# A change to a kernel

A Trainium2 kernel in raw Bass. Each change is traced through the code before it is run; then its result is given, and at the end why.

## The inputs

From the reference program:

~~~python
D_MODEL = 1024
BATCH = 1
SEQ = 256
DEPTH = 2
M_HEADS = 4
M_HEAD_DIM = 64
M_WIDTH = M_HEADS * M_HEAD_DIM
A_HEADS = 8
A_HEAD_DIM = 64
A_WIDTH = A_HEADS * A_HEAD_DIM
S_GROUPS = 16
S_GROUP_DIM = 16
S_WIDTH = S_GROUPS * S_GROUP_DIM
S_STATE = 64
D_MIX = M_WIDTH + A_WIDTH + S_WIDTH
CONV_K = 4
M_CHUNK = 64
MOBA_BLOCK = 256
MOBA_TOPK = 3
MOBA_QCHUNK = 32
ROPE_THETA = 500000.0
ROPE_DIM = A_HEAD_DIM // 4
N_GROUPS = 4
EXPERTS_PER_GROUP = 8
N_EXPERTS = N_GROUPS * EXPERTS_PER_GROUP
EXPERT_TOPK = 2
D_EXPERT = 512
DISPATCH_BLOCK = 128
EPS = 1e-6
COL_SIZES = [M_WIDTH, M_WIDTH, M_WIDTH, M_WIDTH, M_HEADS, M_HEADS,
             A_WIDTH, A_WIDTH, A_WIDTH,
             S_WIDTH]
D_IN = int(sum(COL_SIZES))
COL_SPLITS = [int(c) for c in np.cumsum(COL_SIZES)[:-1]]
kernel_name = "hymba_style_mlstm_moba_s5_hmoe"
F32 = jnp.float32
~~~

The reference program's inputs, by name, type and shape:

~~~text
x: float32 [1, 256, 1024]
norm1_g: float32 [2, 1024]
w_in: float32 [2, 1024, 2824]
m_bias_i: float32 [2, 4]
m_bias_f: float32 [2, 4]
m_conv_w: float32 [2, 4, 512]
m_conv_b: float32 [2, 512]
m_out_g: float32 [2, 4, 64]
a_q_g: float32 [2, 64]
a_k_g: float32 [2, 64]
a_out_g: float32 [2, 8, 64]
s_a_re: float32 [2, 16, 64]
s_a_im: float32 [2, 16, 64]
s_b_re: float32 [2, 16, 64, 16]
s_b_im: float32 [2, 16, 64, 16]
s_c_re: float32 [2, 16, 16, 64]
s_c_im: float32 [2, 16, 16, 64]
s_d: float32 [2, 16, 16]
s_log_dt: float32 [2, 16]
s_glu_w: float32 [2, 256, 256]
s_glu_b: float32 [2, 256]
s_out_g: float32 [2, 16, 16]
w_out: float32 [2, 1024, 1024]
norm2_g: float32 [2, 1024]
r_group_w: float32 [2, 1024, 4]
r_group_b: float32 [2, 4]
r_expert_w: float32 [2, 1024, 32]
r_expert_b: float32 [2, 32]
e_w_gate: float32 [2, 32, 1024, 512]
e_w_up: float32 [2, 32, 1024, 512]
e_w_down: float32 [2, 32, 512, 1024]
~~~

## The kernel

This version passes the check below. Parts that the changes do not touch are left out, as marked.

~~~python
import math
from contextlib import ExitStack
from functools import partial
import numpy as np
import concourse.bass as bass
from concourse import mybir
L = 2
T = 256
D = 1024
P = 128
NT = T // P
KD = D // P
DIN = 2824
MH, AH, HD = 4, 8, 64
SG, SH, SS = 16, 16, 64
ST = SG * SS // P
NE, DE = 32, 512
KF = DE // P
UT = 32
PAIR = 2 * UT
NPAIR = NE // 2
MAXN = 32
Q = 4
NCH = T // Q
NQ = NCH + Q
NTILE = 11
TILE = 4096
GAP = 8
EPS = 1e-6
NEG = -1e30
MASKED = -2.0 ** 100
LARGE = 2.0 ** 63
TURN = 6.283185
ROUND = 12582912.0
GRID = 3072.0
# ... lines 36 to 39 left out
ALU = mybir.AluOpType
ACT = mybir.ActivationFunctionType
X = mybir.AxisListType.X
C_IDENT = 0
C_MQK = 128
C_BEFORE = 256
C_ONES = 384
C_BLK = 512
C_CMASK = 640
C_T = 768
C_TT = C_T + PAIR + 1
C_COS = C_TT + NQ
C_SIN = C_COS + NT * 8
C_GID = C_SIN + NT * 8
C_P = C_GID + NE
C_EPS = C_P + 1
C_MHALF = C_EPS + 1
NC = C_MHALF + 2
C_SEL = NC
R_CW, R_CB, R_MG, R_AG, R_SG, R_SD, R_GB, R_LR, R_LI, R_DT = 0, 16, 20, 22, 26, 28, 30, 32, 40, 48
NR = 56
def halves(a):
    bits = np.ascontiguousarray(a.astype(np.float32)).view(np.uint32)
    assert not (bits & 0xffff).any()
    return (bits[:, 0::2] >> 16 | bits[:, 1::2]).astype(np.uint32).view(np.float32)
def constants():
    c = np.zeros((P, NC + MH * P), np.float32)
# ... lines 67 to 82 left out
    for h in range(MH):
        c[h, C_SEL + P * h:C_SEL + P * h + P] = 1
    c[:, C_GID:C_GID + NE] = np.arange(NE) // 8
    c[:, C_P] = p
    c[:, C_EPS] = EPS
    c[:, C_MHALF:C_MHALF + 2] = -0.5
    return c
def build(nc, out, consts, x, norm1_g, w_in, m_bias_i, m_bias_f, m_conv_w, m_conv_b, m_out_g, a_q_g, a_k_g, a_out_g,
          s_a_re, s_a_im, s_b_re, s_b_im, s_c_re, s_c_im, s_d, s_log_dt, s_glu_w, s_glu_b, s_out_g, w_out, norm2_g,
          r_group_w, r_group_b, r_expert_w, r_expert_b, e_w_gate, e_w_up, e_w_down):
    with ExitStack() as ctx:
        def sb(name, shape, dt=F32):
            return ctx.enter_context(nc.sbuf_tensor(name, shape, dt))
        def sem(name):
            return ctx.enter_context(nc.semaphore(name))
        flat = sb("ring", [P, NTILE * TILE + GAP + 2 * T])
        def tile(t, o=0, n=TILE):
            a = TILE * t + (GAP if t == NTILE - 1 else 0) + o
            return flat[:, a:a + n]
        def over(t, o, shape):
            n = math.prod(shape)
            names = " ".join(f"x{i}" for i in range(len(shape)))
            sizes = {f"x{i}": n for i, n in enumerate(shape)}
            return tile(t, o, n).rearrange(f"p ({names}) -> p {names}", **sizes)
        cst = sb("cst", [P, NC])
        xres = sb("xres", [P, NT, D])
        xs = over(7, 0, (NT, D))
        hT = sb("hT", [P, KD, T])
        late = NTILE * TILE + GAP
        mixT = flat[:, late - 6 * T:late + 2 * T].rearrange("p (k t) -> p k t", k=KD)
        small = sb("small", [P, 330])
# ... lines 114 to 145 left out
        probT = over(0, 1024, (2, 512))
        vm = flat[:, TILE * (NTILE - 1):TILE * (NTILE - 1) + NT * MH * (HD + 1)]
        v65 = vm[:, :].rearrange("p (j h d) -> p j h d", j=NT, h=MH)
        so = over(10, 512, (NT, T))
# ... lines 150 to 152 left out
        bT = mixT[:, :, :].rearrange("p k t -> p (k t)").rearrange("p (r i n) -> p r i n", r=2, i=ST)
        ctl = sb("ctl", [1, 2 + 2 * NPAIR], I32)
        past = sb("past", [1, 2])
        idx = sb("idx", [P, 2, NT, 8], U32)
# ... lines 157 to 165 left out
        Y = work[:, 512:1024]
# ... lines 167 to 175 left out
        rt = so[:, :, :].rearrange("p j n -> p (j n)")
        rv = vm[:, 0:512]
        PS = ctx.enter_context(nc.psum_tensor("PS", [P, 8, 512], F32))
        ident = cst[:, C_IDENT:C_IDENT + P]
        ones = cst[:, C_ONES:C_ONES + P]
        eps = cst[:, C_EPS:C_EPS + 1]
        s_cst = sem("constants_in")
        s_x = sem("x_in")
        s_gain = sem("gains_in")
        s_par = [sem(f"{k}_in") for k in ("rows", "s5_and_head_weights", "router_weights", "glu_weights_and_selectors")]
        NPAR = (10, 8, 4, 2)
        s_win = [sem(f"w_in_{c}") for c in range(6)]
        s_wo = sem("w_out_in")
        s_tile = [sem(f"expert_tile_in_{t}") for t in range(NTILE)]
        s_pj = sem("projected")
        s_xad = sem("residual_added")
        s_xca = sem("residual_copied_by_scalar")
        s_xcv = sem("residual_copied_by_vector")
        s_half = [sem(f"last_down_half_in_{u}") for u in range(2)]
        s_rs = sem("row_scales")
        s_dg = sem("row_scales_diagonal")
        s_rsp = sem("row_scales_spread")
        s_rsb = sem("row_scales_by_feature")
        s_xT = sem("xs_turned")
        s_hTv = sem("hT_by_vector")
        s_hTa = sem("hT_by_scalar")
        s_dr = sem("log_steps_spread")
        s_pcp = sem("columns_turned")
        s_pc = sem("columns_ready")
        s_cm = sem("C_masked")
        s_cTp = sem("C_turned")
        s_cT = sem("CT_ready")
        s_bb = sem("B_discrete")
        s_bTp = sem("B_turned")
        s_bT = sem("BT_ready")
        s_dt = sem("steps_exponent")
        s_lr = sem("decay_exponents")
# ... lines 213 to 305 left out
        s_dd = sem("pair_down_product")
        s_used = (s_gd, s_ud, s_dd)
        s_hw = sem("pair_weighted_hits")
        s_eg = sem("pair_gate_exp")
# ... lines 310 to 316 left out
        def sc(o, n=ST):
            return small[:, o:o + n]
        ss, rs, nrs = sc(0, 2), sc(2, 2), sc(4, 2)
        phih, phil, dtc, fr, fi, den, t0, t1 = (sc(16 + 8 * i) for i in range(8))
# ... lines 321 to 359 left out
        C_NP, C_PASS = 1, 1 + NPAIR
        c_tot, c_p0 = ctl[0:1, 0:1], ctl[0:1, C_PASS:C_PASS + 1]
        x_v = x.rearrange("b (j p) d -> p (b j) d", p=P)
        out_v = out.rearrange("b (j p) d -> p (b j) d", p=P)
        win_v = w_in.rearrange("l (p k) n -> l p k n", k=KD)
        wo_v = w_out.rearrange("l (k p) n -> l p k n", p=P)
        we_v = [w.rearrange("l e (p k) f -> (l e) p (k f)", p=P) for w in (e_w_gate, e_w_up, e_w_down)]
        CH = [[(2568, 256), (1024, 8)], [(1032, 512)], [(1544, 512)], [(2056, 512)], [(0, 512)], [(512, 512)]]
        def wchunk(c):
            w = sum(n for _, n in CH[c])
            t = (8, 9, 0, 1, 2, 3)[c]
            return tile(t, 0, KD * w).rearrange("p (k n) -> p k n", k=KD)
        wout = flat[:, 8 * TILE:10 * TILE].rearrange("p (k n) -> p k n", k=KD)
        NLOAD = 3 * NE
        def expert_of(n):
            return 2 * (n // 6) + n % 2
        def kind_of(n):
            return n % 6 // 2
        def arrivals(l, n):
            t = n % NTILE
            return t, 16 * (l * len(range(t, NLOAD, NTILE)) + n // NTILE + 1)
        def at(ap, l):
            return ap[bass.ds(l, 1)]
        block = ctx.enter_context(nc.Block())
        def wait_apart(eng, s, value):
            if isinstance(value, int):
                eng.wait_ge(s, value)
                return
            value = eng.to_reg(value)
            eng.wait_ge(s_cst, 16)
            eng.wait_ge(s, value)
        QK_BANK = (6, 7, 6, 7)
        OUT_BANK = (2, 7, 3, 5)
        def unit(u):
            if u < 2:
                return 0, P, range(u, AH, 2)
            h0 = (0, 4, 1, 5)[u - 2]
            return 1, T, range(h0, h0 + 3, 2)
        def xads(n, j):
            return 4 * (n // 2) + 2 * j + 2
        def wait_rows(eng, n, j):
            if n == 0:
                eng.wait_ge(s_x, 16)
            elif n % 2:
                eng.wait_ge(s_xad, xads(n, j))
            else:
                eng.wait_ge((s_xca, s_xcv)[j], n)
        def load_small(eng, l, groups=(0, 1, 2)):
            n = [0, 0, 0, 0]
            def par(dst, src, g=0):
                n[g] += 1
                if g in groups:
                    eng.dma_start(dst, src).then_inc(s_par[g], 16)
            def row(r, src, k):
                par(rows[r:r + k, :], src)
            row(R_LR, at(s_a_re, l).rearrange("l (i a) s -> (l i) (a s)", a=2), ST)
            row(R_LI, at(s_a_im, l).rearrange("l (i a) s -> (l i) (a s)", a=2), ST)
            par(ldt[:, 0:2], at(s_log_dt, l).rearrange("l (i a) -> (l i) a", a=2))
            row(R_CW, at(m_conv_w, l).rearrange("l j (c p) -> (l j c) p", p=P), 16)
            row(R_CB, at(m_conv_b, l).rearrange("l (c p) -> (l c) p", p=P), 4)
            row(R_MG, at(m_out_g, l).rearrange("l (c h) d -> (l c) (h d)", h=2), 2)
            row(R_AG, at(a_out_g, l).rearrange("l (c h) d -> (l c) (h d)", h=2), 4)
            row(R_SG, at(s_out_g, l).rearrange("l (c h) d -> (l c) (h d)", h=8), 2)
            row(R_SD, at(s_d, l).rearrange("l (c h) d -> (l c) (h d)", h=8), 2)
            row(R_GB, at(s_glu_b, l).rearrange("l (c p) -> (l c) p", p=P), 2)
            par(bi[:, 0:1], at(m_bias_i, l).rearrange("l h -> h l"), 1)
            par(bi[:, 1:2], at(m_bias_f, l).rearrange("l h -> h l"), 1)
            for r, (b, c) in enumerate(((s_b_re, s_c_re), (s_b_im, s_c_im))):
                par(cmat[:, r], at(c, l).rearrange("l (c g) h s -> (l g h) c s", c=2), 1)
                par(bmat[:, r], at(b, l).rearrange("l (i a) s h -> (l a s) i h", a=2), 1)
            par(qkg[:, 0, :], at(a_q_g, l).broadcast_to([P, HD]), 1)
            par(qkg[:, 1, :], at(a_k_g, l).broadcast_to([P, HD]), 1)
            par(gluw[:, :, :], at(s_glu_w, l).rearrange("l (c p) n -> (l p) c n", p=P), 3)
            par(sel[0:MH, :, :].rearrange("p h n -> p (h n)"), consts[0:MH, C_SEL:C_SEL + MH * P], 3)
            par(rw[:, :, 0:4], at(r_group_w, l).rearrange("l (p k) n -> (l p) k n", k=KD), 2)
            par(rw[:, :, 4:36], at(r_expert_w, l).rearrange("l (p k) n -> (l p) k n", k=KD), 2)
            par(rb[:, 0:4], at(r_group_b, l).broadcast_to([P, 4]), 2)
            par(rb[:, 4:36], at(r_expert_b, l).broadcast_to([P, NE]), 2)
            assert tuple(n) == NPAR, n
        def parameters(eng, g, l):
            eng.wait_ge(s_par[g], 16 * NPAR[g] * (l + 1))
        @block.sync
        def _(sp):
            def load_matrix(l, n):
                t = n % NTILE
                sp.dma_start(tile(t), we_v[kind_of(n)][l * NE + expert_of(n)]).then_inc(s_tile[t], 16)
            def load_chunk(c, l):
                a = 0
                for c0, n in CH[c]:
                    sp.dma_start(wchunk(c)[:, :, a:a + n], at(win_v, l)[0, :, :, c0:c0 + n]).then_inc(s_win[c], 16)
                    a += n
            for c in range(6):
                load_chunk(c, 0)
            load_small(sp, 0, (3,))
            def layer(l, last):
                sp.wait_ge(s_uT, l + 1)
                for k in range(Q):
                    for m in range(4):
                        sp.dma_start(u4[32 * k:32 * k + 32, m::4, :], uT[32 * m:32 * m + 32, :, Q - 1 - k, :]).then_inc(s_u4, 16)
                sp.wait_ge(s_pj, 12 * l + 4)
                sp.dma_start(wout, at(wo_v, l)[0]).then_inc(s_wo, 16)
                for n in range(3):
                    sp.wait_ge(s_pj, 12 * l + (8 + 2 * n))
                    load_matrix(l, 1 + n)
                sp.wait_ge(s_z, l + 1)
                sp.wait_ge(s_pv, 6 * l + 6)
                sp.wait_ge(s_on, 2 * l + 2)
                load_matrix(l, 0)
                sp.wait_ge(s_onT, 2 * l + 2)
                load_matrix(l, 6)
                sp.wait_ge(s_mixm, l + 1)
                load_matrix(l, 4)
                load_matrix(l, 5)
                sp.wait_ge(s_np, MH * l + MH)
                load_matrix(l, 7)
                sp.wait_ge(s_op, 4 * l + 4)
                load_matrix(l, 8)
                load_matrix(l, 9)
                wait_apart(sp, s_ctl, l + 1)
                load_matrix(l, 10)
                if not last:
                    load_small(sp, l + 1, (0,))
                def tile_free(n):
                    m = n - NTILE
                    if m % 2 == 0:
                        c = C_PASS + 1 + m // 6
                        done = sp.value_load(ctl[0:1, c:c + 1], min_val=1, max_val=L * MAXN)
                        wait_apart(sp, s_used[kind_of(m)], done)
                for n in range(NTILE, NLOAD):
                    tile_free(n)
                    if n < NLOAD - 2:
                        load_matrix(l, n)
                for half in range(2):
                    for n in range(NLOAD - 2, NLOAD):
                        sp.dma_start(tile(n % NTILE, 2048 * half, 2048),
                                     we_v[kind_of(n)][l * NE + expert_of(n), :, 2048 * half:2048 * half + 2048]
                                     ).then_inc(s_tile[n % NTILE] if half else s_half[n % 2], 16)
                if not last:
                    for c, n in enumerate((96, 97, 99, 100, 101, 102)):
                        tile_free(n)
                        load_chunk(c, l + 1)
                    load_small(sp, l + 1, (3,))
            for l in range(L):
                layer(l, l == L - 1)
            for h in range(2):
                for j in range(NT):
                    sp.wait_ge((s_xca, s_xcv)[j], 2 * (L - 1) + h + 1)
                    c = slice(512 * h, 512 * h + 512)
                    sp.dma_start(out_v[:, j, c], xres[:, j, c]).then_inc(s_out, 16)
            sp.wait_ge(s_out, 16 * 4)
        @block.gpsimd
        def _(pool):
            load_small(pool, 0, (1, 2))
            for l in range(L):
                if l:
                    pool.wait_ge(s_moe, 4 * l)
                pool.memset(v65[:, :, :, HD], 1.0).then_inc(s_zr, 1)
                pool.memset(bb[:, :, :, :, :], 0.0).then_inc(s_zr, 1)
                pool.memset(taps, 0.0).then_inc(s_zr, 1)
                if l + 1 < L:
                    pool.wait_ge(s_ctl, l + 1)
                    load_small(pool, l + 1, (1, 2))
        @block.scalar
        def _(act):
            def rows_gathered(gath, gs, n):
                act.wait_ge(gath, n + 1)
                act.copy(rows_g, PS[:, 0, :]).then_inc(gs, 1)
            def one_pass(n):
                act.wait_ge(s_gd, n + 1)
                act.activation(es, PS[:, 1, 0:256], ACT.Exp, scale=-1.0).then_inc(s_eg, 1)
                rows_gathered(s_gath, s_gs, n)
                act.wait_ge(s_hps, n + 1)
                act.copy(hTe.rearrange("p c s -> p (c s)"), PS[:, 2, 256:512]).then_inc(s_hte, 1)
                act.wait_ge(s_dd, n + 1)
                act.copy(Y, PS[:, 3, :]).then_inc(s_ys, 1)
# ... lines 535 to 553 left out
            def log_term(out_, in_):
                act.activation(out_, in_, ACT.Abs)
                act.drain()
                act.activation(out_, out_, ACT.Exp, scale=-1.0)
                act.drain()
                return act.activation(out_, out_, ACT.Ln, bias=1.0)
            act.dma_start(cst[:, :], consts[:, 0:NC]).then_inc(s_cst, 16)
            act.dma_start(xres[:, :, :], x_v).then_inc(s_x, 16)
# ... lines 562 to 567 left out
            for l in range(L):
# ... lines 569 to 593 left out
                def qk_out(a, j):
                    n = 2 * a + j
                    act.wait_ge(s_pj, 12 * l + (3 + n))
                    bank = PS[:, (2, 3, 0, 1)[n], :]
                    act.activation(qk[:, j, a, :], bank, ACT.Copy, scale=rs[:, j:j + 1])
                    if a:
                        act.wait_ge(s_qn, 4 * l + (j + 1))
                    act.activation(sqr[:, j, :], bank, ACT.Square, scale=rs[:, j:j + 1]).then_inc(s_aq, 1)
                def rms(out_, in_, w):
                    act.activation(out_, in_, ACT.Ln, bias=eps, scale=1.0 / w)
                    act.drain()
                    return act.activation(out_, out_, ACT.Exp, scale=-0.5)
                def qkT_out(n):
                    a, j = n // 2, n % 2
                    act.wait_ge(s_qTp, 4 * l + (n + 1))
                    act.copy(qkT[:, a, :, P * j:P * j + P],
                             PS[:, QK_BANK[n], :].rearrange("p (c t) -> p c t", c=4)).then_inc(s_qT, 1)
                def av_out(j):
                    act.wait_ge(s_pj, 12 * l + (7 + j))
                    act.activation(av[:, j, :], PS[:, 2 + j, :], ACT.Copy, scale=rs[:, j:j + 1]).then_inc(s_av, 1)
                def vo_out(j):
                    act.wait_ge(s_pj, 12 * l + (11 + j))
                    act.activation(v65[:, j, :, 0:HD], PS[:, j, 0:256].rearrange("p (h d) -> p h d", h=MH), ACT.Copy,
                                   scale=rs[:, j:j + 1]).then_inc(s_vm, 1)
                    act.activation(so[:, j, :], PS[:, j, 256:512], ACT.Exp, scale=nrs[:, j:j + 1]).then_inc(s_oe, 1)
                def softmax_exp(u):
                    j, w, hs = unit(u)
                    act.wait_ge(s_mx, 6 * l + (u + 1))
                    if u >= 2:
                        act.wait_ge(s_pTp, 6 * l + (u - 1))
                    for i, h in enumerate(hs):
                        last = act.activation(prob[:, u % 2, w * i:w * i + w], PS[:, 6 + u % 2, w * i:w * i + w], ACT.Exp,
                                              bias=amx[:, j, h:h + 1], scale=qsc[:, j, h:h + 1],
                                              accum_out=ars[:, j, h:h + 1])
                    last.then_inc(s_pr, 1)
                def rms_heads(j):
                    act.wait_ge(s_osq, 2 * l + (j + 1))
                    rms(oss[:, j, :], oss[:, j, :], HD).then_inc(s_ors, 1)
                def decay_exp(h):
                    act.wait_ge(s_dp, MH * l + (h + 1))
                    if h >= 2:
                        act.wait_ge(s_pm, MH * l + (h - 1))
                    act.activation(dec[:, h % 2, 0:256], PS[:, 6, 0:256], ACT.Exp, bias=aT[:, 0, 0, h:h + 1])
                    act.activation(dec[:, h % 2, 256:384], PS[:, 6, 256:384], ACT.Exp,
                                   bias=aT[:, 1, 0, h:h + 1]).then_inc(s_de, 1)
                def sigmoid(ready, e, l):
                    act.wait_ge(ready, l + 1)
                    act.activation(e, e, ACT.Ln, bias=1.0)
                    act.drain()
                    return act.activation(e, e, ACT.Exp, scale=-1.0)
                qk_out(0, 0)
                qk_out(0, 1)
# ... lines 646 to 658 left out
                for m in range(4):
                    r = slice(32 * m, 32 * m + 32)
                    last = act.copy(taps[r, :, :, r], PS[r, 6, 0:256].rearrange("p (a k h) -> p a k h", a=2, k=Q))
                last.then_inc(s_tap, 1)
# ... lines 663 to 710 left out
                wait_apart(act, s_ctl, l + 1)
                total = act.value_load(c_tot, min_val=NPAIR, max_val=MAXN - 1)
                p0 = act.value_load(c_p0, min_val=0, max_val=(L - 1) * (MAXN - 1))
                with act.Fori(0, total) as q:
                    one_pass(p0 + q)
# ... lines 716 to 720 left out
        def _(dve):
            V = nc.vector
# ... lines 723 to 726 left out
            def bcast(ap, n):
                return ap.unsqueeze(len(ap.shape)).broadcast_to(list(ap.shape) + [n])
            def norm_rows(l, gi):
                n = 2 * l + gi
                dve.wait_ge(s_gain, 32 * L)
                for j in range(NT):
                    dve.wait_ge(s_xT, 4 * n + 2 * j + 1)
                    V.tensor_tensor(hT[:, 0:4, P * j:P * j + P], PS[:, 2 * j, :].rearrange("p (k t) -> p k t", k=4),
                                    bcast(gT[:, l, gi, 0:4], P), ALU.mult).then_inc(s_hTv, 1)
            def rows_turned(l, turned, xte, n):
                dve.wait_ge(turned, n + 1)
                V.tensor_tensor(xTe, PS[:, 0, :].rearrange("p (k s) -> p k s", k=KD), bcast(gT[:, l, 1, :], PAIR),
                                ALU.mult).then_inc(xte, 1)
            iota = cst[:, C_T:C_T + PAIR]
            def row_hits(ready, slots, place):
                for j in range(NT):
                    for a in range(2):
                        V.tensor_scalar(hit3[:, a, j, :], slots, place[:, a, j:j + 1], rs[:, j:j + 1], ALU.is_equal,
                                        ALU.mult)
                V.drain()
                V.tensor_tensor(hit, hit3[:, 0], hit3[:, 1], ALU.add).then_inc(ready, 1)
            def hits(ready):
                row_hits(ready, iota, sh)
                V.tensor_scalar(sh, sh, -float(PAIR), None, ALU.add)
                V.drain()
            def one_pass(l, n):
                for j in range(NT):
                    for a in range(2):
                        V.tensor_scalar(hit2[:, a, j, :], iota, sw[:, a, j:j + 1], wgt[:, j, a:a + 1], ALU.is_equal,
                                        ALU.mult)
                V.drain()
                for h in range(2):
                    last = V.tensor_tensor(hitw[:, :, h, :], hit2[:, 0], hit2[:, 1], ALU.add)
                last.then_inc(s_hw, 1)
                V.tensor_scalar(sw, sw, -float(PAIR), None, ALU.add)
                hits(s_hit)
                dve.wait_ge(s_eg, n + 1)
                V.tensor_scalar(es, es, 1.0, None, ALU.add)
                V.drain()
                V.reciprocal(es, es)
                V.drain()
                V.tensor_tensor(es, es, PS[:, 1, 0:256], ALU.mult)
                V.drain()
                dve.wait_ge(s_ud, n + 1)
                V.tensor_tensor(hx, es, PS[:, 2, 0:256], ALU.mult).then_inc(s_h, 1)
                dve.wait_ge(s_wt, n + 1)
                V.tensor_copy(hitT.rearrange("p j t -> p (j t)"), PS[:, 1, 256:512]).then_inc(s_wpt, 1)
                rows_turned(l, s_rT, s_xte, n)
            dve.wait_ge(s_cst, 16)
            dve.wait_ge(s_x, 16)
            for l in range(L):
# ... lines 778 to 908 left out
                def squares(n):
                    a, j = n // 2, n % 2
                    dve.wait_ge(s_aq, 4 * l + (n + 1))
                    V.tensor_reduce(qss[:, j, a, :], sqr[:, j, :].rearrange("p (h d) -> p h d", h=AH), X,
                                    ALU.add).then_inc(s_qn, 1)
# ... lines 914 to 998 left out
                def maxima(u):
                    j, w, hs = unit(u)
                    h = slice(hs.start, hs.stop, 2)
                    m = amx[:, j, h]
                    dve.wait_ge(s_as, 6 * l + (u + 1))
                    V.tensor_reduce(m, PS[:, 6 + u % 2, :].rearrange("p (h k) -> p h k", k=w), X, ALU.max)
                    V.drain()
                    V.scalar_tensor_tensor(m, m, -1.0, qsc[:, j, h], ALU.mult, ALU.mult).then_inc(s_mx, 1)
                def turned(u):
                    dve.wait_ge(s_pTp, 6 * l + (u + 1))
                    if u >= 2:
                        dve.wait_ge(s_pv, 6 * l + (u - 1))
                    V.tensor_copy(probT[:, u % 2, :], PS[:, 5, :]).then_inc(s_pT, 1)
                def heads(j):
                    dve.wait_ge(s_pv, 6 * l + (2 if j == 0 else 6))
                    dve.wait_ge(s_pr, 6 * l + (2 if j == 0 else 6))
                    V.reciprocal(ars[:, j, :], ars[:, j, :])
                    V.drain()
                    o = qk[:, j, 0, :].rearrange("p (h d) -> p h d", h=AH)
                    V.tensor_tensor(o, PS[:, 2 + j, :].rearrange("p (h d) -> p h d", h=AH), bcast(ars[:, j, :], HD), ALU.mult)
                    V.drain()
                    V.tensor_tensor(osq, qk[:, j, 0, :], qk[:, j, 0, :], ALU.mult)
                    V.drain()
                    V.tensor_reduce(oss[:, j, :], osq.rearrange("p (h d) -> p h d", h=AH), X,
                                    ALU.add).then_inc(s_osq, 1)
                def scaled(j):
                    dve.wait_ge(s_ors, 2 * l + (j + 1))
                    o = qk[:, j, 0, :].rearrange("p (h d) -> p h d", h=AH)
                    V.tensor_tensor(o, o, bcast(oss[:, j, :], HD), ALU.mult).then_inc(s_on, 1)
                def m_weights(h):
                    dve.wait_ge(s_de, MH * l + (h + 1))
                    dve.wait_ge(s_sp, MH * l + (h + 1))
                    if h >= 1:
                        dve.wait_ge(s_np, MH * l + h)
                    V.scalar_tensor_tensor(pm, PS[:, 4, 0:384], 0.125, dec[:, h % 2, :], ALU.mult,
                                           ALU.mult).then_inc(s_pm, 1)
# ... lines 1035 to 1072 left out
                def heads_turned(j):
                    dve.wait_ge(s_onT, 2 * l + (j + 1))
                    V.tensor_tensor(mixT[:, 2:6, P * j:P * j + P],
                                    PS[:, (4, 5)[j], :].rearrange("p (c t) -> p c t", c=4),
                                    bcast(pc[:, R_AG:R_AG + 4], P), ALU.mult).then_inc(s_mixa, 1)
# ... lines 1078 to 1123 left out
                for n in range(4):
                    j, h = n // 2, n % 2
                    dve.wait_ge(s_op, 4 * l + (n + 1))
                    r = slice(512 * h, 512 * h + 512)
                    V.tensor_tensor(xres[:, j, r], xres[:, j, r], PS[:, OUT_BANK[n], :], ALU.add).then_inc(s_xad, 1)
                V.drain()
# ... lines 1130 to 1148 left out
                V.drain()
                gid = cst[:, C_GID:C_GID + NE].unsqueeze(1).broadcast_to([P, NT, NE])
                V.tensor_tensor(elp, gid, gsel.broadcast_to([P, NT, NE]), ALU.not_equal)
                V.drain()
                V.scalar_tensor_tensor(elp, elp, NEG, lg[:, :, 4:36], ALU.mult, ALU.add)
# ... lines 1154 to 1165 left out
                V.reciprocal(pgs, pgs)
                iota_e = cst[:, C_T:C_T + NE].unsqueeze(1).broadcast_to([P, NT, NE])
                for a in range(2):
                    V.tensor_tensor(mk[:, a], iota_e, eid[:, :, a:a + 1].broadcast_to([P, NT, NE]), ALU.is_equal)
                V.drain()
                V.tensor_tensor(mks, mk[:, 0], mk[:, 1], ALU.add).then_inc(s_mk, 1)
# ... lines 1172 to 1206 left out
                V.drain()
                V.tensor_tensor_scan(pend, cst[:, C_ONES:C_ONES + NPAIR], npass, 0.0, ALU.mult, ALU.add)
                V.scalar_tensor_tensor(rnk, fr32, float(UT), rnk, ALU.mult, ALU.add)
                V.drain()
# ... lines 1211 to 1214 left out
                V.drain()
                V.tensor_tensor(rnk, rnk, rv[:, 160:192].unsqueeze(1).broadcast_to([P, NT, NE]), ALU.add)
                V.drain()
                for a in range(2):
# ... lines 1219 to 1226 left out
                V.tensor_copy(c_p0, past[:, 0:1])
                V.tensor_copy(c_tot, pend[0:1, NPAIR - 1:NPAIR])
                V.tensor_copy(ctl[:, C_NP:C_NP + NPAIR], npass[0:1, :])
                V.drain()
                V.tensor_copy(past[:, 0:1], upr[:, NPAIR - 1:NPAIR])
                V.tensor_copy(ctl[:, C_PASS + 1:C_PASS + 1 + NPAIR], upr).then_inc(s_ctl, 1)
                wait_apart(dve, s_ctl, l + 1)
                total = dve.value_load(c_tot, min_val=NPAIR, max_val=MAXN - 1)
                p0 = dve.value_load(c_p0, min_val=0, max_val=(L - 1) * (MAXN - 1))
                rows_turned(l, s_rT0, s_xte0, l)
                with dve.Fori(0, total) as q:
# ... lines 1238 to 1243 left out
        def _(pe):
            def turn_xs(l, gi, meanwhile=lambda: None):
                n = 2 * l + gi
                for j in range(NT):
                    wait_rows(pe, n, j)
                    if n and n % 2 == 0:
                        pe.wait_ge(s_xcv, n - 1)
                    for k in range(KD):
                        last = pe.transpose(PS[:, 2 * j + k // 4, P * (k % 4):P * (k % 4) + P], xres[:, j, k::KD], ident)
                        if k % 4 == 3:
                            last.then_inc(s_xT, 1)
            def turned_xs(l, gi, j):
                n = 2 * l + gi
                pe.wait_ge(s_hTv, 2 * n + j + 1)
                pe.wait_ge(s_hTa, 2 * n + j + 1)
            def gather(ready):
                for j in range(NT):
                    for h in range(2):
                        last = pe.matmul(PS[64 * h:64 * h + 64, 0, :], hit[:, j, :], xres[:, j, 512 * h:512 * h + 512],
                                         start=j == 0, stop=j == NT - 1)
                last.then_inc(ready, 1)
            def turn_gathered(ready):
                for k in range(KD):
                    for h in range(2):
                        r = slice(64 * h, 64 * h + 64)
                        last = pe.matmul(PS[r, 0, PAIR * k:PAIR * k + PAIR], rows_g[r, k::KD], ident[r, r], start=True,
                                         stop=True)
                last.then_inc(ready, 1)
            def combine(n):
                pe.wait_ge(s_ys, n + 1)
                for h in range(2):
                    for j in range(NT):
                        r = slice(64 * h, 64 * h + 64)
                        pe.matmul(PS[:, 4 + 2 * j + h, :], hitT[r, j, :], Y[r, :], start=False, stop=False)
            def combine_last(n):
                pe.wait_ge(s_ys, n + 1)
                for h in range(2):
                    for j in range(NT):
                        r = slice(64 * h, 64 * h + 64)
                        pe.matmul(PS[:, 4 + 2 * j + h, :], hitT[r, j, :], Y[r, :], start=False,
                                  stop=True).then_inc(s_moe, 1)
            def one_pass(l, n, i):
                last_pair = i == NPAIR - 1
                def weights(kind):
                    for u in range(2):
                        t, count = arrivals(l, 6 * i + 2 * kind + u)
                        pe.wait_ge(s_tile[t], count)
                        yield tile(t)
                def in_product(kind, bank):
                    w = [t.rearrange("p (k n c) -> p k n c", k=KD, c=KF) for t in weights(kind)]
                    for k in range(KD):
                        for h in range(2):
                            for u in range(2):
                                o = 64 * h + UT * u
                                last = pe.matmul(PS[o:o + UT, bank, 0:256], xTe[:, k, UT * u:UT * u + UT],
                                                 w[u][:, k, :, 2 * h:2 * h + 2], start=k == 0, stop=k == KD - 1)
                    last.then_inc(s_used[kind], 1)
                pe.wait_ge(s_xte0, l + 1)
                pe.wait_ge(s_xte, n + 1)
                in_product(0, 1)
                combine(n)
                in_product(1, 2)
                pe.wait_ge(s_hit, n + 1)
                gather(s_gath)
                pe.wait_ge(s_h, n + 1)
                for c in range(2):
                    last = pe.transpose(PS[:, 2, T + P * c:T + P * c + P], hx[:, c::2], ident)
                last.then_inc(s_hps, 1)
                pe.wait_ge(s_hw, n + 1)
                for j in range(NT):
                    last = pe.transpose(PS[:, 1, T + P * j:T + P * j + P],
                                        hitw[:, j, :, :].rearrange("p h s -> p (h s)"), ident)
                last.then_inc(s_wt, 1)
                wait_apart(pe, s_gs, n + 1)
                turn_gathered(s_rT)
                if last_pair:
                    for u in range(2):
                        pe.wait_ge(s_half[u], 16 * l + 16)
                    w = [tile((NLOAD - 2 + u) % NTILE).rearrange("p (k n) -> p k n", k=KF) for u in range(2)]
                else:
                    w = [t.rearrange("p (k n) -> p k n", k=KF) for t in weights(2)]
                pe.wait_ge(s_hte, n + 1)
                for c in range(KF):
                    if last_pair and c == 2:
                        for t in weights(2):
                            pass
                    for h in range(2):
                        for u in range(2):
                            o = 64 * h + UT * u
                            hc = 64 * (c // 2) + UT * u
                            last = pe.matmul(PS[o:o + UT, 3, :], hTe[:, c % 2, hc:hc + UT],
                                             w[u][:, c, 512 * h:512 * h + 512], start=c == 0, stop=c == KF - 1)
                last.then_inc(s_dd, 1)
                pe.wait_ge(s_wpt, n + 1)
            pe.sem_inc(s_ys, 1)
            pe.sem_inc(s_xte, 1)
            pe.wait_ge(s_cst, 16)
            for l in range(L):
                turn_xs(l, 0)
                parameters(pe, 0, l)
                pe.transpose(PS[:, 7, 0:R_DT], rows[:, :], ident[0:R_DT, 0:R_DT])
                pe.wait_ge(s_dr, l + 1)
                pe.transpose(PS[:, 7, R_DT:NR], ldts, ident[0:ST, 0:ST]).then_inc(s_pcp, 1)
                turned_xs(l, 0, 0)
                turned_xs(l, 0, 1)
                def by_feature(bank, half, c, col):
                    for k in range(KD):
                        last = pe.matmul(PS[:, bank, T * half:T * half + T], wchunk(c)[:, k, col:col + P], hT[:, k, :],
                                         start=k == 0, stop=k == KD - 1)
                    return last
                def by_token(j, bank, c, ks=range(KD)):
                    for k in ks:
                        last = pe.matmul(PS[:, bank, :], hT[:, k, P * j:P * j + P], wchunk(c)[:, k, 0:512],
                                         start=k == 0, stop=k == KD - 1)
                    return last
                pe.wait_ge(s_win[0], 32 * l + 32)
                by_feature(0, 0, 0, 0)
# ... lines 1361 to 1417 left out
                def turn_qk(n):
                    a, j = n // 2, n % 2
                    pe.wait_ge(s_qkn, 4 * l + (n + 1))
                    if n == 0:
                        pe.wait_ge(s_tap, l + 1)
                    elif n == 1:
                        pe.wait_ge(s_gT, l + 1)
                    else:
                        pe.wait_ge(s_qT, 4 * l + (n - 1))
                    for c in range(4):
                        last = pe.transpose(PS[:, QK_BANK[n], P * c:P * c + P], qk[:, j, a, P * c:P * c + P], ident)
                    last.then_inc(s_qTp, 1)
# ... lines 1430 to 1456 left out
                def decay(h):
                    if h:
                        pe.wait_ge(s_de, MH * l + h)
                    else:
                        pe.wait_ge(s_pr, 6 * l + 5)
                    for o, t0_, n in ((0, 0, T), (T, P, P)):
                        pe.matmul(PS[:, 6, o:o + n], sel[0:MH, h, :],
                                  gr[5][:, t0_:t0_ + n], start=True, stop=False)
                        last = pe.matmul(PS[:, 6, o:o + P], mask, one16, start=False, stop=True)
                    last.then_inc(s_dp, 1)
                def score(h):
                    if h == 0:
                        pe.wait_ge(s_qkm, l + 1)
                        pe.wait_ge(s_mixa, 2 * l + 1)
                    r = slice(64 * (h % 2), 64 * (h % 2) + 64)
                    for o, s0, t0_, n in ((0, 0, 0, T), (T, P, P, P)):
                        last = pe.matmul(PS[:, 4, o:o + n], qkm[r, 2 + h // 2, s0:s0 + P],
                                         qkm[r, h // 2, t0_:t0_ + n], start=True, stop=True)
                    last.then_inc(s_sp, 1)
                def vo_part(n):
                    j = n // 2
                    if n == 0:
                        pe.wait_ge(s_win[5], 16 * l + 16)
                    if n % 2 == 0:
                        pe.wait_ge(s_cv, 2 * l + (j + 1))
                    last = by_token(j, j, 5, range(4 * (n % 2), 4 * (n % 2) + 4))
                    if n % 2 == 1:
                        last.then_inc(s_pj, 1)
                def m_values(h):
                    if h == 0:
                        pe.wait_ge(s_oe, 2 * l + 2)
                    pe.wait_ge(s_pm, MH * l + (h + 1))
                    w = HD + 1
                    pe.matmul(PS[:, 0, w * h:w * h + w], pm[:, 0:P], v65[:, 0, h, :], start=True, stop=True)
                    pe.matmul(PS[:, 1, w * h:w * h + w], pm[:, P:T], v65[:, 0, h, :], start=True, stop=False)
                    pe.matmul(PS[:, 1, w * h:w * h + w], pm[:, T:T + P], v65[:, 1, h, :], start=False,
                              stop=True).then_inc(s_np, 1)
                def scores(u):
                    j, w, hs = unit(u)
                    if u >= 2:
                        pe.wait_ge(s_pr, 6 * l + (u - 1))
                    else:
                        pe.wait_ge(s_qT, 4 * l + 4)
                    for i, h in enumerate(hs):
                        r = slice(64 * (h % 2), 64 * (h % 2) + 64)
                        pe.matmul(PS[:, 6 + u % 2, w * i:w * i + w], qkT[r, 0, h // 2, P * j:P * j + P],
                                  qkT[r, 1, h // 2, 0:w], start=True, stop=False)
                        last = pe.matmul(PS[:, 6 + u % 2, w * i + w - P:w * i + w], one16, mask, start=False, stop=True)
                    last.then_inc(s_as, 1)
                def turn_probs(u):
                    pe.wait_ge(s_pr, 6 * l + (u + 1))
                    if u == 0:
                        pe.wait_ge(s_ge, l + 1)
                    else:
                        pe.wait_ge(s_pT, 6 * l + u)
                    for i in range(4):
                        last = pe.transpose(PS[:, 5, P * i:P * i + P], prob[:, u % 2, P * i:P * i + P], ident)
                    last.then_inc(s_pTp, 1)
                def values(u):
                    j, w, hs = unit(u)
                    pe.wait_ge(s_pT, 6 * l + (u + 1))
                    for i, h in enumerate(hs):
                        for k in range(w // P):
                            last = pe.matmul(PS[:, 2 + j, HD * h:HD * h + HD], probT[:, u % 2, w * i + P * k:w * i + P * k + P],
                                             av[:, k, HD * h:HD * h + HD], start=k == 0, stop=k == w // P - 1)
                    last.then_inc(s_pv, 1)
# ... lines 1523 to 1547 left out
                def turn_heads(j):
                    pe.wait_ge(s_on, 2 * l + (j + 1))
                    if j == 0:
                        pe.wait_ge(s_glx, l + 1)
                    for c in range(4):
                        last = pe.transpose(PS[:, (4, 5)[j], P * c:P * c + P], qk[:, j, 0, P * c:P * c + P], ident)
                    last.then_inc(s_onT, 1)
                def out_part(n, ks):
                    j, h = n // 2, n % 2
                    if 2 in ks:
                        pe.wait_ge(s_mixa, 2 * l + (j + 1))
                    if 6 in ks:
                        pe.wait_ge(s_mixs, l + 1)
                    for k in ks:
                        last = pe.matmul(PS[:, OUT_BANK[n], :], mixT[:, k, P * j:P * j + P],
                                         wout[:, k, 512 * h:512 * h + 512], start=k == 2, stop=k == 1)
                    return last
                decay(0)
                values(3)
# ... lines 1567 to 1603 left out
                def busy(n):
                    for k in range(n):
                        pe.matmul(PS[:, 4 + 2 * (k % 2), :], ident, cst[:, 0:512], start=True, stop=True)
# ... lines 1607 to 1617 left out
                bef = cst[:, C_BEFORE:C_BEFORE + P]
                pe.matmul(PS[:, 1, 0:NE], bef, mks[:, 0, :], start=True, stop=True)
                pe.matmul(PS[:, 1, NE:2 * NE], ones, mks[:, 0, :], start=True, stop=False)
                pe.matmul(PS[:, 1, NE:2 * NE], bef, mks[:, 1, :], start=False, stop=True)
                pe.matmul(PS[:, 1, 2 * NE:3 * NE], ones, mks[:, 0, :], start=True, stop=False)
                pe.matmul(PS[:, 1, 2 * NE:3 * NE], ones, mks[:, 1, :], start=False, stop=True).then_inc(s_rk, 1)
                for j in range(NT):
                    for h in range(2):
# ... lines 1626 to 1630 left out
                wait_apart(pe, s_ctl, l + 1)
                for i in range(NPAIR):
                    passes = pe.value_load(ctl[0:1, C_NP + i:C_NP + i + 1], min_val=1, max_val=MAXN // 2)
                    past_n = pe.value_load(ctl[0:1, C_PASS + i:C_PASS + i + 1], min_val=0, max_val=L * MAXN)
                    with pe.Fori(0, passes) as q:
                        one_pass(l, past_n + q, i)
                n = pe.value_load(ctl[0:1, C_PASS + NPAIR:C_PASS + NPAIR + 1], min_val=1, max_val=L * MAXN)
                combine_last(n)
_INS = ["x", "norm1_g", "w_in", "m_bias_i", "m_bias_f", "m_conv_w", "m_conv_b", "m_out_g", "a_q_g", "a_k_g", "a_out_g",
        "s_a_re", "s_a_im", "s_b_re", "s_b_im", "s_c_re", "s_c_im", "s_d", "s_log_dt", "s_glu_w", "s_glu_b", "s_out_g",
        "w_out", "norm2_g", "r_group_w", "r_group_b", "r_expert_w", "r_expert_b", "e_w_gate", "e_w_up", "e_w_down"]
def kernel(**inputs):
# ... lines 1643 to 1650 left out
    args = [nc.dram_tensor(name, a.shape, _mybir.dt.from_np(a.dtype), kind="ExternalInput").ap()
            for name, a in arrays.items()]
    out = nc.dram_tensor("out_0_dram", (1, T, D), _mybir.dt.float32, kind="ExternalOutput").ap()
# ... lines 1654 to 1657 left out
~~~

## The check

Each version is built for the chip and then run in the instruction-level simulator with its race detector on. The run must end, and the outputs must be finite and agree with the reference within bounds. A version can fail by a data race, a semaphore race, a deadlock, NaN or inf, wrong values, a read of memory that it has not written, or a refusal by the build. The simulator fills memory that was never written with NaN and refuses most reads of bytes that still belong to an earlier tile. The race detector takes semaphore waits and drains, with what follows from them, as order. Queue order serves between TensorE's matmuls and transposes, except in the row-tile case below; on another engine it does not order a compute instruction's write after an earlier compute instruction's read, whatever the distance. It also counts as data races, when nothing orders them, two engines on one PSUM bank and 32-partition quadrant, reads included; two matmuls from different row tiles of one tiling mode into one bank and quadrant; and two Pool instructions in which different Q7 cores both read or both write the same 16 partitions, the cores being counted from each operand's start partition. A wait on an engine's compute instruction covers its earlier compute instructions. Most reads of SBUF or PSUM bytes last written under another tensor's name are refused, padding included.

## Change 1, to the kernel above

~~~diff
--- before.py
+++ after.py
@@ -191,7 +191,7 @@
         s_xad = sem("residual_added")
         s_xca = sem("residual_copied_by_scalar")
         s_xcv = sem("residual_copied_by_vector")
-        s_half = [sem(f"last_down_half_in_{u}") for u in range(2)]
+        s_first = [sem(f"first_half_of_{k}_used") for k in ("gate", "up", "down")]
         s_rs = sem("row_scales")
         s_dg = sem("row_scales_diagonal")
         s_rsp = sem("row_scales_spread")
@@ -377,7 +377,7 @@
             return n % 6 // 2
         def arrivals(l, n):
             t = n % NTILE
-            return t, 16 * (l * len(range(t, NLOAD, NTILE)) + n // NTILE + 1)
+            return t, 32 * (l * len(range(t, NLOAD, NTILE)) + n // NTILE + 1)
         def at(ap, l):
             return ap[bass.ds(l, 1)]
         block = ctx.enter_context(nc.Block())
@@ -440,9 +440,13 @@
             eng.wait_ge(s_par[g], 16 * NPAR[g] * (l + 1))
         @block.sync
         def _(sp):
+            def load_half(l, n, half):
+                t = n % NTILE
+                c = slice(TILE // 2 * half, TILE // 2 * half + TILE // 2)
+                sp.dma_start(tile(t)[:, c], we_v[kind_of(n)][l * NE + expert_of(n), :, c]).then_inc(s_tile[t], 16)
             def load_matrix(l, n):
-                t = n % NTILE
-                sp.dma_start(tile(t), we_v[kind_of(n)][l * NE + expert_of(n)]).then_inc(s_tile[t], 16)
+                for half in range(2):
+                    load_half(l, n, half)
             def load_chunk(c, l):
                 a = 0
                 for c0, n in CH[c]:
@@ -479,21 +483,25 @@
                 load_matrix(l, 10)
                 if not last:
                     load_small(sp, l + 1, (0,))
+                def half_free(n, half):
+                    m = n - NTILE
+                    c = C_PASS + 1 + m // 6
+                    done = sp.value_load(ctl[0:1, c:c + 1], min_val=1, max_val=L * MAXN)
+                    wait_apart(sp, (s_first, s_used)[half][kind_of(m)], done)
                 def tile_free(n):
-                    m = n - NTILE
-                    if m % 2 == 0:
-                        c = C_PASS + 1 + m // 6
-                        done = sp.value_load(ctl[0:1, c:c + 1], min_val=1, max_val=L * MAXN)
-                        wait_apart(sp, s_used[kind_of(m)], done)
-                for n in range(NTILE, NLOAD):
-                    tile_free(n)
-                    if n < NLOAD - 2:
-                        load_matrix(l, n)
-                for half in range(2):
-                    for n in range(NLOAD - 2, NLOAD):
-                        sp.dma_start(tile(n % NTILE, 2048 * half, 2048),
-                                     we_v[kind_of(n)][l * NE + expert_of(n), :, 2048 * half:2048 * half + 2048]
-                                     ).then_inc(s_tile[n % NTILE] if half else s_half[n % 2], 16)
+                    if (n - NTILE) % 2 == 0:
+                        half_free(n, 1)
+                for n in range(NTILE, NLOAD - 1, 2):
+                    for half in range(2):
+                        half_free(n, half)
+                        for u in range(2):
+                            if n + u < NLOAD - 2 or half == 0:
+                                load_half(l, n + u, half)
+                half_free(NLOAD - 1, 0)
+                load_half(l, NLOAD - 1, 0)
+                half_free(NLOAD - 1, 1)
+                for n in range(NLOAD - 2, NLOAD):
+                    load_half(l, n, 1)
                 if not last:
                     for c, n in enumerate((96, 97, 99, 100, 101, 102)):
                         tile_free(n)
@@ -1283,20 +1291,25 @@
                         pe.matmul(PS[:, 4 + 2 * j + h, :], hitT[r, j, :], Y[r, :], start=False,
                                   stop=True).then_inc(s_moe, 1)
             def one_pass(l, n, i):
-                last_pair = i == NPAIR - 1
                 def weights(kind):
                     for u in range(2):
+                        yield tile((6 * i + 2 * kind + u) % NTILE)
+                def wait_half(kind, half):
+                    for u in range(2):
                         t, count = arrivals(l, 6 * i + 2 * kind + u)
-                        pe.wait_ge(s_tile[t], count)
-                        yield tile(t)
+                        pe.wait_ge(s_tile[t], count - 16 * (1 - half))
                 def in_product(kind, bank):
                     w = [t.rearrange("p (k n c) -> p k n c", k=KD, c=KF) for t in weights(kind)]
                     for k in range(KD):
+                        if k % 4 == 0:
+                            wait_half(kind, k // 4)
                         for h in range(2):
                             for u in range(2):
                                 o = 64 * h + UT * u
                                 last = pe.matmul(PS[o:o + UT, bank, 0:256], xTe[:, k, UT * u:UT * u + UT],
                                                  w[u][:, k, :, 2 * h:2 * h + 2], start=k == 0, stop=k == KD - 1)
+                        if k == 3:
+                            last.then_inc(s_first[kind], 1)
                     last.then_inc(s_used[kind], 1)
                 pe.wait_ge(s_xte0, l + 1)
                 pe.wait_ge(s_xte, n + 1)
@@ -1316,23 +1329,19 @@
                 last.then_inc(s_wt, 1)
                 wait_apart(pe, s_gs, n + 1)
                 turn_gathered(s_rT)
-                if last_pair:
-                    for u in range(2):
-                        pe.wait_ge(s_half[u], 16 * l + 16)
-                    w = [tile((NLOAD - 2 + u) % NTILE).rearrange("p (k n) -> p k n", k=KF) for u in range(2)]
-                else:
-                    w = [t.rearrange("p (k n) -> p k n", k=KF) for t in weights(2)]
+                w = [t.rearrange("p (k n) -> p k n", k=KF) for t in weights(2)]
                 pe.wait_ge(s_hte, n + 1)
                 for c in range(KF):
-                    if last_pair and c == 2:
-                        for t in weights(2):
-                            pass
+                    if c % 2 == 0:
+                        wait_half(2, c // 2)
                     for h in range(2):
                         for u in range(2):
                             o = 64 * h + UT * u
                             hc = 64 * (c // 2) + UT * u
                             last = pe.matmul(PS[o:o + UT, 3, :], hTe[:, c % 2, hc:hc + UT],
                                              w[u][:, c, 512 * h:512 * h + 512], start=c == 0, stop=c == KF - 1)
+                    if c == 1:
+                        last.then_inc(s_first[2], 1)
                 last.then_inc(s_dd, 1)
                 pe.wait_ge(s_wpt, n + 1)
             pe.sem_inc(s_ys, 1)
~~~

### Trace

1. The hunks in order.
   - Semaphores: `s_half` (two) is removed and `s_first` (three: gate, up, down) is added.
   - `arrivals` counts 32 per load of a tile instead of 16.
   - `load_half(l, n, half)` moves columns 0:2048 or 2048:4096 of tile `n % 11`. Both halves increment `s_tile[t]` by 16. `load_matrix` issues both.
   - SP refill: `half_free` waits on `s_first[kind]` for half 0 and `s_used[kind]` for half 1. The loop runs over pairs, with a tail for loads 94 and 95.
   - PE `one_pass`: `weights` now only yields tiles. `wait_half` waits on `s_tile[t] >= count - 16` for half 0 and `>= count` for half 1. `s_first[kind]` is incremented at k == 3.
   - PE down product: the `last_pair` case is gone, `wait_half(2, c // 2)` is at c = 0 and 2, and `s_first[2]` is incremented at c == 1.

2. Do the halves match the operand layout? A gate or up tile is `"p (k n c)"` with k = 8, so each k takes 512 columns. Thus k 0..3 is 0:2048 and k 4..7 is 2048:4096. A down tile is `"p (k n)"` with k = 4 and 1024 columns each, so c 0,1 is the first half. `w[u][:, k]` before the second wait stays inside half 0. `tile(10)` keeps its GAP offset because `tile(t)[:, c]` slices the returned view. The source is [128, 2048] and the destination is [128, 2048]. Shapes and columns agree.

3. Do the totals agree? Tile 0 holds loads 0, 11, ..., 88, nine of them. For l = 0, n = 0, `arrivals` gives 32, and n = 11 gives 64. For l = 1, n = 0 it gives 32 * 10 = 320, after nine loads of 32 = 288 in layer 0. Each load is now two DMAs of 16, the tail included, so no total wait starves.

4. The SP refill loop. `range(11, 95, 2)` gives 11, 13, ..., 93.
   - n = 11: m = 0, kind 0, index `C_PASS + 1`. After `s_first[0]`, half 0 of loads 11 and 12 goes to tiles 0 and 1. After `s_used[0]`, half 1 goes there.
   - n = 51: m = 40, kind 2, 40 // 6 = 6. Down of pair 6 is waited for, with index `C_PASS + 7`, which is the passes through pair 6.
   - n = 93: m = 82, kind 2, pair 13. Half 0 of 93 and 94 is loaded, then half 1 of 93 only, since 94 < 94 is false.
   - Tail: load 95 has m = 84, kind 0, pair 14. Its half 0 follows `s_first[0]`, and the second halves of 94 and 95 follow `s_used[0]`. Tile 6 was already released by the wait for load 93.

5. Can this wait in a cycle? Each refill needs a product 11 or 12 loads earlier. The last one, half 1 of loads 94 and 95, needs the gate of pair 14, whose loads 84 and 85 were issued in the main loop. The down product of pair 15 comes later. No cycle appears.

6. Is `s_first` counted properly? It rises once per pass at k == 3 of `in_product` and at c == 1 of the down product. `done` is the cumulative pass count through that pair, so the wait requires the last pass of the pair to have read half 0. Matmuls complete in program order, by the Trainium skill's page on TensorE, so the last matmul of k = 3 covers the earlier ones. The WAR on half 0 is covered.

7. The next-layer chunks. `tile_free(96)` has m = 85 and adds no wait; tile 8 last held load 85, gate of pair 14, which `half_free(95, 1)` covered. 97 waits for m = 86; 99, 101 wait for m = 88 and 90; 100 and 102 ride on those before them. These stay covered.

8. Does `s_tile[t] >= count - 16` identify half 0? In `load_matrix(l, 1)`, SP issues half 0 and half 1 of tile 1 back to back with nothing between, both `.then_inc(s_tile[1], 16)`. PE on pair 0 waits `s_tile[0] >= 16` and `s_tile[1] >= 16` for l = 0. Half 1's increments are in flight beside half 0's. The Trainium skill's page on DMA says that when two DMAs in flight share one semaphore, later engine completions can fill the count, that completion is not FIFO per issuing engine, and that each in-flight buffer needs its own semaphore. So 16 can consist of, say, 10 from half 0 and 6 from half 1. Is another line ordering the two? No wait stands between the calls in `load_matrix`. The removed code used `s_half[n % 2]` for the first halves and `s_tile` for the second, keeping the counts apart.

9. Does the steady state separate them better? Half 0 of load 11 follows `s_first[0]`, and half 1 follows `s_used[0]`, which does not wait for half 0's arrival. PE can still wait for the value 48 while both are outstanding. The same doubt holds.

10. The reverse direction is also open. For pair 0 with one pass, PE finishes k = 3 on tile 0 and increments `s_first[0]`. SP may then issue half 0 of load 11, which adds 16 to `s_tile[0]`. PE next waits `s_tile[0] >= 32`, intended for half 1 of load 0. Nothing makes half 1 of load 0 land before load 11's half 0 is issued, so 16 + 16 can be reached with a stranger's increments. This is a second ambiguous wait.

11. What follows in data? A wait met early would let matmuls read tile columns a DMA is still writing, which is a data race as consequence. The cause, a threshold that different increments can satisfy, exists in the first `wait_half(0, 0)` of layer 0.

12. Remaining places. The down product still waits `s_hte` before reading `hTe`, and moving `wait_half` after it changes no other order. `s_dd` is still incremented after c = 3. The semaphore total rises by one; other declarations are left out and are not judged. Extra `value_load` calls on SP follow the earlier form; register use by the builder is not shown.

13. Weighing: layouts, totals and release waits hold. The shared `s_tile[t]` with an intermediate threshold is structural and occurs at the first pair, independent of data. The forecast is a report of a semaphore race at the `count - 16` wait on `s_tile`; a data race on the tile's columns is the second possibility.

Verdict before the run: it fails with a semaphore race (chance of passing: 5 in 100).

### Result

The version failed with a semaphore race.

~~~text
SemaphoreRace: PE (I-4757) waits for semaphore $114 expert_tile_in_0 >= 16, which can be met by SP (I-92) (incremented it to 16) and also by SP (I-93) (incremented it to 32): on hardware the wait may pass after either.
~~~

## Trying a fix

Steps 8 to 10 found it: I-92 and I-93 are tile 0's two halves on `expert_tile_in_0`, and PE's I-4757 wants 16. Each half needs its own count. Six per half suffice: loads 2p and 2p+1 share one, and loads 2p+12, 2p+13 follow PE's wait.

~~~diff
--- before.py
+++ after.py
@@ -187,5 +187,5 @@
         s_win = [sem(f"w_in_{c}") for c in range(6)]
         s_wo = sem("w_out_in")
-        s_tile = [sem(f"expert_tile_in_{t}") for t in range(NTILE)]
+        s_tile = [sem(f"expert_half_{h}_in_{p}") for h in range(2) for p in range(6)]
         s_pj = sem("projected")
         s_xad = sem("residual_added")
@@ -376,7 +376,6 @@
         def kind_of(n):
             return n % 6 // 2
-        def arrivals(l, n):
-            t = n % NTILE
-            return t, 32 * (l * len(range(t, NLOAD, NTILE)) + n // NTILE + 1)
+        def arrivals(l, n, half):
+            return s_tile[6 * half + n // 2 % 6], 32 * (l * (NLOAD // 12) + n // 12 + 1)
         def at(ap, l):
             return ap[bass.ds(l, 1)]
@@ -444,5 +443,6 @@
                 t = n % NTILE
                 c = slice(TILE // 2 * half, TILE // 2 * half + TILE // 2)
-                sp.dma_start(tile(t)[:, c], we_v[kind_of(n)][l * NE + expert_of(n), :, c]).then_inc(s_tile[t], 16)
+                sp.dma_start(tile(t)[:, c],
+                             we_v[kind_of(n)][l * NE + expert_of(n), :, c]).then_inc(arrivals(l, n, half)[0], 16)
             def load_matrix(l, n):
                 for half in range(2):
@@ -1296,7 +1296,6 @@
                         yield tile((6 * i + 2 * kind + u) % NTILE)
                 def wait_half(kind, half):
-                    for u in range(2):
-                        t, count = arrivals(l, 6 * i + 2 * kind + u)
-                        pe.wait_ge(s_tile[t], count - 16 * (1 - half))
+                    s, count = arrivals(l, 6 * i + 2 * kind, half)
+                    pe.wait_ge(s, count)
                 def in_product(kind, bank):
                     w = [t.rearrange("p (k n c) -> p k n c", k=KD, c=KF) for t in weights(kind)]
~~~

Each wait counts both loads of one half, 32 per turn, with eight turns per layer. Load 2p+12 is released by `s_first` or `s_used` of the product that waited for load 2p+1, so its increments follow that wait. Twelve semaphores replace eleven; the total is not printed, and the build could refuse one more. A left-out use of `s_tile` or `arrivals` would also break. Both seem less likely than a pass. Chance of passing: 79 in 100.

The patched version passed the check.

The run confirms that the patched version builds and passes, so the added semaphore fits; it was not run on a chip. The patch cures the fault: both halves stay separate, with early waits and early refills kept. It adds no wait and uses one more semaphore. It also closes step 10's ambiguity, since load 11's first half no longer raises the count awaited for load 0's second half; no run tested that alone.

## Why change 1 failed

A wait must not be one that different increments can meet. An increment that it does not count is safe when ordered after the wait, or after the increments that it counts. The Trainium skill's DMA page gives the reason: each DMA's 16 is a sum over engines that finish independently.

Before the change, a load on `s_tile[t]` was one DMA, and its tile was refilled only after `s_used`, behind PE's wait. Loads 94 and 95 were split, with first halves on `s_half`.

A chip could read stale weights here: that page reports stale data on trn2 from two in-flight DMAs sharing a semaphore.

The trace in hindsight. The forecast before the change's run was right. Step 8 decided it, with the very semaphore and threshold of the message.

Step 5 is false in "Each refill needs a product 11 or 12 loads earlier": half 1 of load 94 waits for the gate product of pair 14, whose loads are 84 and 85, so 10 and 9 earlier. Its finding of no cycle still agrees with the code.

The message settles step 8's doubt only. Step 10's second ambiguity follows from the code but is not in the message.

Step 12 left the unseen semaphore declarations and register use unjudged; the patched version built and passed with `half_free` and its `value_load` calls kept, and with one semaphore more.

To carry over. When one load is split into two DMAs on one semaphore, check every wait for an intermediate count: unless something orders the second DMA's increments after that wait, or after the first DMA's increments, each part needs its own semaphore or the wait must cover both. Check also, where a slot is released in parts, that the next load's increments on the same semaphore are ordered after the wait for the current load's full count, or after the increments that this wait counts.
